# Attention output in the stick-breaking stage: four column ranges of the PSUM accumulator, paired evacuation and a four-part staging buffer

A Trainium2 kernel in raw Bass, reviewed for correctness before it was run.

## The reference

~~~python
import math
import jax, jax.numpy as jnp
from jax import lax
import numpy as np
D_MODEL = 1024
BATCH = 1
SEQ = 2048
DEPTH = 1
SSM_WIDTH = D_MODEL // 2
SSM_GROUP = 16
SSM_GROUPS = SSM_WIDTH // SSM_GROUP
SSM_STATE = 64
SB_HEAD_DIM = 64
SB_WIDTH = D_MODEL // 2
SB_HEADS = SB_WIDTH // SB_HEAD_DIM
MIX_WIDTH = SSM_WIDTH + SB_WIDTH
IN_WIDTH = SSM_WIDTH + 3 * SB_WIDTH
Q_BLOCK = 128
MEM_LEN = 256
XA_HEADS = 4
XA_HEAD_DIM = 128
XA_WIDTH = XA_HEADS * XA_HEAD_DIM
D_FF = 4 * D_MODEL
NORM_EPS = 1e-6
DT_MIN = 1e-3
DT_MAX = 1e-1
kernel_name = "hymba_s5_stickbreaking_block"
def rmsnorm(x, g):
    xf = x.astype(jnp.float32)
    xf = xf * lax.rsqrt(jnp.mean(xf * xf, axis=-1, keepdims=True) + NORM_EPS)
    return (xf * g.astype(jnp.float32)).astype(x.dtype)
def _linear_recurrence_combine(left, right):
    a_l, b_l = left
    a_r, b_r = right
    return a_r * a_l, a_r * b_l + b_r
def s5_mixer(u, a_re, a_im, log_dt, b_re, b_im, c_re, c_im, d_skip, w_glu):
    bsz, seq, _ = u.shape
    f32 = jnp.float32
    uf = u.astype(f32).reshape(bsz, seq, SSM_GROUPS, SSM_GROUP)
    lam = lax.complex(a_re.astype(f32), a_im.astype(f32))
    dt = jnp.exp(log_dt.astype(f32))[:, None]
    a_bar = jnp.exp(lam * dt)
    b = lax.complex(b_re.astype(f32), b_im.astype(f32))
    b_bar = ((a_bar - 1.0) / lam)[..., None] * b
    c = lax.complex(c_re.astype(f32), c_im.astype(f32))
    bu = jnp.einsum('bsgc,gpc->bsgp', uf.astype(jnp.complex64), b_bar)
    a_seq = jnp.broadcast_to(a_bar[None, None], (1, seq, SSM_GROUPS, SSM_STATE))
    _, states = lax.associative_scan(_linear_recurrence_combine, (a_seq, bu), axis=1)
    y = jnp.einsum('bsgp,gcp->bsgc', states, c).real + d_skip.astype(f32).reshape(SSM_GROUPS, SSM_GROUP) * uf
    y = jax.nn.gelu(y.reshape(bsz, seq, SSM_WIDTH))
    y = y * jax.nn.sigmoid(y @ w_glu.astype(f32))
    return y.astype(u.dtype)
def stick_breaking_attention(q, k, v):
    bsz, seq, h, dh = q.shape
    nblk = seq // Q_BLOCK
    scale = dh ** -0.5
    qb = q.reshape(bsz, nblk, Q_BLOCK, h, dh).transpose(1, 0, 2, 3, 4)
    key_pos = jnp.arange(seq)
    def block(args):
        qi, i = args
        logits = jnp.einsum('bqhd,bkhd->bhqk', qi, k, preferred_element_type=jnp.float32) * scale
        q_pos = i * Q_BLOCK + jnp.arange(Q_BLOCK)
        mask = key_pos[None, :] < q_pos[:, None]
        log_beta = jax.nn.log_sigmoid(logits)
        log_1m_beta = jnp.where(mask, jax.nn.log_sigmoid(-logits), 0.0)
        after = lax.cumsum(log_1m_beta, axis=3, reverse=True) - log_1m_beta
        w = jnp.where(mask, jnp.exp(log_beta + after), 0.0)
        return jnp.einsum('bhqk,bkhd->bqhd', w.astype(v.dtype), v)
    out = lax.map(block, (qb, jnp.arange(nblk)))
    return out.transpose(1, 0, 2, 3, 4).reshape(bsz, seq, h, dh)
def memory_cross_attention(h, mem_n, w_q, w_kv, g_q, g_k, w_o):
    bsz, seq, _ = h.shape
    mlen = mem_n.shape[1]
    q = (h @ w_q).reshape(bsz, seq, XA_HEADS, XA_HEAD_DIM)
    kv = mem_n @ w_kv
    k = kv[..., :XA_WIDTH].reshape(bsz, mlen, XA_HEADS, XA_HEAD_DIM)
    v = kv[..., XA_WIDTH:].reshape(bsz, mlen, XA_HEADS, XA_HEAD_DIM)
    q = rmsnorm(q, g_q)
    k = rmsnorm(k, g_k)
    scores = jnp.einsum('bqhd,bkhd->bhqk', q, k, preferred_element_type=jnp.float32) * (XA_HEAD_DIM ** -0.5)
    p = jax.nn.softmax(scores, axis=-1).astype(v.dtype)
    o = jnp.einsum('bhqk,bkhd->bqhd', p, v).reshape(bsz, seq, XA_WIDTH)
    return o @ w_o
def setup_inputs(seed: int = 0) -> dict:
    key = jax.random.key(seed)
    ks = jax.random.split(key, 32)
    def nrm(k, shape, scale):
        return jax.random.normal(k, shape, jnp.float32) * scale
    def gain(k, shape):
        return 1.0 + 0.01 * jax.random.normal(k, shape, jnp.float32)
    L = DEPTH
    n = jnp.arange(SSM_STATE, dtype=jnp.float32)
    return {
        "x": nrm(ks[0], (BATCH, SEQ, D_MODEL), 1.0),
        "mem": nrm(ks[1], (BATCH, MEM_LEN, D_MODEL), 1.0),
        "g_mix": gain(ks[2], (L, D_MODEL)),
        "w_in": nrm(ks[3], (L, D_MODEL, IN_WIDTH), D_MODEL ** -0.5),
        "ssm_a_re": -0.5 + 0.01 * jax.random.normal(ks[4], (L, SSM_GROUPS, SSM_STATE), jnp.float32),
        "ssm_a_im": jnp.pi * n + 0.01 * jax.random.normal(ks[5], (L, SSM_GROUPS, SSM_STATE), jnp.float32),
        "ssm_log_dt": jax.random.uniform(ks[6], (L, SSM_GROUPS), jnp.float32, math.log(DT_MIN), math.log(DT_MAX)),
        "ssm_b_re": nrm(ks[7], (L, SSM_GROUPS, SSM_STATE, SSM_GROUP), (2 * SSM_GROUP) ** -0.5),
        "ssm_b_im": nrm(ks[8], (L, SSM_GROUPS, SSM_STATE, SSM_GROUP), (2 * SSM_GROUP) ** -0.5),
        "ssm_c_re": nrm(ks[9], (L, SSM_GROUPS, SSM_GROUP, SSM_STATE), 0.5),
        "ssm_c_im": nrm(ks[10], (L, SSM_GROUPS, SSM_GROUP, SSM_STATE), 0.5),
        "ssm_d": nrm(ks[11], (L, SSM_WIDTH), 1.0),
        "ssm_w_glu": nrm(ks[12], (L, SSM_WIDTH, SSM_WIDTH), SSM_WIDTH ** -0.5),
        "sb_g_q": gain(ks[13], (L, SB_HEAD_DIM)),
        "sb_g_k": gain(ks[14], (L, SB_HEAD_DIM)),
        "g_out_ssm": gain(ks[15], (L, SSM_WIDTH)),
        "g_out_sb": gain(ks[16], (L, SB_WIDTH)),
        "w_out": nrm(ks[17], (L, MIX_WIDTH, D_MODEL), MIX_WIDTH ** -0.5),
        "g_xa": gain(ks[18], (L, D_MODEL)),
        "g_mem": gain(ks[19], (L, D_MODEL)),
        "xa_w_q": nrm(ks[20], (L, D_MODEL, XA_WIDTH), D_MODEL ** -0.5),
        "xa_w_kv": nrm(ks[21], (L, D_MODEL, 2 * XA_WIDTH), D_MODEL ** -0.5),
        "xa_g_q": gain(ks[22], (L, XA_HEAD_DIM)),
        "xa_g_k": gain(ks[23], (L, XA_HEAD_DIM)),
        "xa_w_o": nrm(ks[24], (L, XA_WIDTH, D_MODEL), XA_WIDTH ** -0.5),
        "g_mlp": gain(ks[25], (L, D_MODEL)),
        "w_up": nrm(ks[26], (L, D_MODEL, D_FF), D_MODEL ** -0.5),
        "w_down": nrm(ks[27], (L, D_FF, D_MODEL), D_FF ** -0.5),
    }
def reference(x, mem, g_mix, w_in, ssm_a_re, ssm_a_im, ssm_log_dt, ssm_b_re, ssm_b_im,
              ssm_c_re, ssm_c_im, ssm_d, ssm_w_glu, sb_g_q, sb_g_k, g_out_ssm, g_out_sb,
              w_out, g_xa, g_mem, xa_w_q, xa_w_kv, xa_g_q, xa_g_k, xa_w_o, g_mlp, w_up, w_down):
    bsz, seq, _ = x.shape
    for l in range(DEPTH):
        h = rmsnorm(x, g_mix[l])
        proj = h @ w_in[l]
        u = proj[..., :SSM_WIDTH]
        q = proj[..., SSM_WIDTH:SSM_WIDTH + SB_WIDTH].reshape(bsz, seq, SB_HEADS, SB_HEAD_DIM)
        k = proj[..., SSM_WIDTH + SB_WIDTH:SSM_WIDTH + 2 * SB_WIDTH].reshape(bsz, seq, SB_HEADS, SB_HEAD_DIM)
        v = proj[..., SSM_WIDTH + 2 * SB_WIDTH:].reshape(bsz, seq, SB_HEADS, SB_HEAD_DIM)
        y_ssm = s5_mixer(u, ssm_a_re[l], ssm_a_im[l], ssm_log_dt[l], ssm_b_re[l], ssm_b_im[l],
                         ssm_c_re[l], ssm_c_im[l], ssm_d[l], ssm_w_glu[l])
        q = rmsnorm(q, sb_g_q[l])
        k = rmsnorm(k, sb_g_k[l])
        y_sb = stick_breaking_attention(q, k, v).reshape(bsz, seq, SB_WIDTH)
        y = jnp.concatenate([rmsnorm(y_ssm, g_out_ssm[l]), rmsnorm(y_sb, g_out_sb[l])], axis=-1)
        x = x + y @ w_out[l]
        h = rmsnorm(x, g_xa[l])
        mem_n = rmsnorm(mem, g_mem[l])
        x = x + memory_cross_attention(h, mem_n, xa_w_q[l], xa_w_kv[l], xa_g_q[l], xa_g_k[l], xa_w_o[l])
        h = rmsnorm(x, g_mlp[l])
        x = x + jnp.square(jax.nn.relu(h @ w_up[l])) @ w_down[l]
    return x
_drawn_inputs = setup_inputs
def setup_inputs(seed=0):
    import zlib
    import numpy as np
    out = dict(_drawn_inputs(seed))
    spreads = {}
    factors = {'g_mix': 6.438,
     'ssm_a_re': 8.0,
     'sb_g_q': 8.0,
     'sb_g_k': 8.0,
     'g_out_ssm': 8.0,
     'g_out_sb': 8.0,
     'g_xa': 8.0,
     'g_mem': 8.0,
     'xa_g_q': 8.0,
     'xa_g_k': 8.0,
     'g_mlp': 7.411}
    for name, (base, spread) in spreads.items():
        noise = np.random.default_rng([zlib.crc32(name.encode()), seed]).standard_normal(out[name].shape)
        drawn = base * np.exp(spread * noise) if base else spread * noise
        out[name] = __import__('jax').numpy.asarray(drawn.astype(out[name].dtype))
    for name, factor in factors.items():
        out[name] = (out[name] * factor).astype(out[name].dtype)
    return out
~~~

## The kernel before

This version passed the check below.

Parts that the change does not touch are left out, as marked.

~~~python
import math
from contextlib import ExitStack, contextmanager
from concourse import mybir
F32 = mybir.dt.float32
F32R = mybir.dt.float32r
BF16 = mybir.dt.bfloat16
I32 = mybir.dt.int32
ALU = mybir.AluOpType
ACT = mybir.ActivationFunctionType
AX_X = mybir.AxisListType.X
P = 128
BANK = 512
D_MODEL = 1024
SEQ = 2048
SSM_WIDTH = 512
SSM_GROUP = 16
SSM_GROUPS = 32
SSM_STATE = 64
HEADS = 8
HEAD = 64
SB_WIDTH = HEADS * HEAD
MEM = 256
XA_HEADS = 4
XA_HEAD = 128
XA_WIDTH = XA_HEADS * XA_HEAD
D_FF = 4096
EPS = 1e-6
KC = D_MODEL // P
SUB = P // SSM_GROUP
CHUNKS = SEQ // SUB
DMA = 16
# ... lines 32 to 39 left out
def semaphores(nc, prefix):
    used = []
    def sem(name):
        used.append(nc.alloc_semaphore(name=prefix + name))
# ... lines 44 to 66 left out
RSQRT_LINKS = 12
# ... lines 68 to 72 left out
class ScanInputs:
    LOADS = 12
    def __init__(self, sem, small, spare, a_re, a_im, log_dt, b_re, b_im, c_re, c_im):
        G, PC, C = SSM_GROUPS, SSM_STATE, SSM_GROUP
# ... lines 77 to 85 left out
    def load(self, sp):
        for part, src in enumerate(self.a):
            for copy in range(2):
                sp.dma_start(self.a_rows[:, part, copy, :], src).then_inc(self.params_in, DMA)
        sp.dma_start(self.dt, self.log_dt.partition_broadcast(P)).then_inc(self.params_in, DMA)
        for h in range(2):
# ... lines 92 to 94 left out
        for part, src in enumerate((self.c[0], self.c[1], self.c[0])):
            sp.dma_start(self.c_rows[:, :, part, :], src.rearrange("(s g) c p -> (g c) s p", s=4)).then_inc(self.params_in, DMA)
def input_projection(nc, spare, scan, x, g_mix, w_in, g_q, g_k, u_dram, q_dram, k_dram, v_dram):
    ROWS = 256
    STEPS = SEQ // ROWS
    with ExitStack() as ctx:
        def sb(name, shape, dt=F32):
            return ctx.enter_context(nc.sbuf_tensor("p_" + name, shape, dt))
        def ps(name, shape):
            return ctx.enter_context(nc.psum_tensor("p_" + name, shape, F32))
# ... lines 105 to 116 left out
        RAW = len(w_raw)
# ... lines 118 to 151 left out
        ACT_TALLIES = [squared, h_hi, qk_squared, qk_hi, copied]
        DVE_TALLIES = [normed, h_lo, qk_normed, qk_lo]
        POOL_TALLIES = [qk_gained]
        PE_TALLIES = [h_turned, product, qk_turned]
        SYNC_TALLIES = qk_stored + v_stored + u_stored
        block = ctx.enter_context(nc.Block())
        W_PIECES = 16
# ... lines 159 to 165 left out
        def _(sp):
# ... lines 167 to 185 left out
            def body(c, b, more):
# ... lines 187 to 191 left out
                def store_qk(m):
                    row = c * ROWS + m % 2 * P
                    dram = (q_dram, k_dram)[m // 2].rearrange("(i a) d t -> a d i t", a=2)
                    sp.wait_ge(qk_lo.sem, qk_lo.at(c, m + 1))
                    for part, src in enumerate((q_hi, q_lo)):
                        for a in range(2):
                            sp.dma_start(dram[a, part * HEAD:(part + 1) * HEAD, :, row:row + P],
                                         src[a * HEAD:(a + 1) * HEAD, m % 2, :, :]).then_inc(qk_stored[m % 2].sem, DMA)
                def store_v(j):
                    row = c * ROWS + j * P
# ... lines 202 to 225 left out
        def _(pool):
# ... lines 227 to 230 left out
            def body(c, b, more):
                for m in range(4):
                    pool.wait_ge(qk_normed.sem, qk_normed.at(c, m + 1))
                    view = qn[:, m % 2, :].rearrange("p (h d) -> p h d", h=HEADS)
                    gain = gq_row[:, m // 2, None, :].to_broadcast([P, HEADS, HEAD])
                    pool.tensor_tensor(view, view, gain, ALU.mult).then_inc(qk_gained.sem, 1)
            steps(pool, body)
# ... lines 238 to 311 left out
        def _(dve):
# ... lines 313 to 339 left out
            def norm_qk(c, j):
                for n in (2 * j, 2 * j + 1):
                    dve.wait_ge(qk_squared.sem, qk_squared.at(c, n + 1))
                    link(dve.tensor_reduce(qstat[:, 0, (n % 2) * HEADS:(n % 2 + 1) * HEADS],
                                           sq[:, n % 2, :].rearrange("p (h d) -> p h d", h=HEADS), AX_X, ALU.add))
                rsqrt_mean(dve, link, qstat[:, 0, :], HEAD, qstat[:, 1, :], qstat[:, 2, :], qstat[:, 3, :])
                for n in (2 * j, 2 * j + 1):
                    dve.wait_ge(qk_turned.sem, qk_turned.at(c - 1, n + 3) if n < 2 else qk_turned.at(c, n - 1))
                    scale = qstat[:, 2, (n % 2) * HEADS:(n % 2 + 1) * HEADS]
                    dve.tensor_tensor(qn[:, n % 2, :].rearrange("p (h d) -> p h d", h=HEADS),
                                      acc[ACC(c_par, n)][:, :].rearrange("p (h d) -> p h d", h=HEADS),
                                      scale[:, :, None].to_broadcast([P, HEADS, HEAD]), ALU.mult
                                      ).then_inc(qk_normed.sem, 1)
            def low_qk(c, m):
# ... lines 354 to 356 left out
            LINKS = RSQRT_LINKS + 2 * (2 + RSQRT_LINKS)
# ... lines 358 to 379 left out
        def _(pe):
# ... lines 381 to 403 left out
            def rows_product(c, b, n):
                j, kind = n % 2, n // 2
                await_bank(c, n)
                pe.wait_ge(w_split, 4 * (kind + 1))
                cols = slice(SSM_WIDTH * (kind + 1), SSM_WIDTH * (kind + 2))
                rows = slice(j * P, (j + 1) * P)
                out = acc[ACC(b, n)][:, :]
                for k in range(KC):
# ... lines 412 to 415 left out
            def feature_product(c, b, f):
                await_bank(c, 6 + f)
                pe.wait_ge(w_split, W_PIECES)
                cols = slice(f * P, (f + 1) * P)
                out = acc[ACC(b, 6 + f)][:, 0:ROWS]
                for k in range(KC):
# ... lines 422 to 449 left out
def W_PIECE(n):
    part = (n // 4 + 1) % 4
    return 2 * (n % 4), slice(part * 512, (part + 1) * 512)
def ACC(parity, n):
    return (10 * parity + n) % 4
# ... lines 455 to 459 left out
        cuts = [tiles * n // parts * P for n in range(parts + 1)]
        for n in range(parts - 1, -1, -1):
            units.append((i, cuts[n], cuts[n + 1], n == parts - 1, n == 0))
    return units
def stick_breaking(nc, q_dram, k_dram, v_dram, yt_dram, ahead):
    BLOCKS = SEQ // P
    HALF = SEQ // 2
    STEPS = HEADS // 2
    SCALE = HEAD ** -0.5
    WIDE = 512
    UNITS = attention_units()
    SLOTS = [(s, a, *u) for s in range(STEPS) for u in UNITS for a in range(2)]
    N = len(SLOTS)
    PER_STEP = N // STEPS
    ZS, ONS, WS, WTS = 5, 6, 6, 8
    LEAD, TURN_LAG, ACT_LAG, DVE_LAG, GATHER_LAG, Y_LAG = 4, 3, 7, 5, 7, 9
    with ExitStack() as ctx:
        def sb(name, shape, dt=F32):
            return ctx.enter_context(nc.sbuf_tensor("a_" + name, shape, dt))
        sem = ctx.enter_context(semaphores(nc, "a_"))
        q2 = [sb(f"q2_{a}", [P, SEQ], F32R) for a in range(2)]
        k2_hi = [[sb(f"k2_hi{a}{r}", [P, HALF], F32R) for r in range(3)] for a in range(2)]
        k2_lo = [[sb(f"k2_lo{a}{r}", [P, HALF], F32R) for r in range(3)] for a in range(2)]
        v = [[sb(f"v{a}{r}", [P, BLOCKS * HEAD // 2]) for r in range(3)] for a in range(2)]
        ident = sb("ident", [P, P])
        ident16 = sb("ident16", [P, P], BF16)
        never16 = sb("never16", [P, P], BF16)
        yt = sb("yt", [P, 2, BANK])
        on = [sb(f"on{b}", [P, WIDE]) for b in range(ONS)]
        left = [[sb(f"left{a}{b}", [P, SEQ + 1]) for b in range(2)] for a in range(2)]
        w = [sb(f"w{b}", [P, WIDE]) for b in range(WS)]
        wt = [sb(f"wt{b}", [P, WIDE // P, P]) for b in range(WTS)]
        one = sb("one", [P, 1])
        z_ps = [ctx.enter_context(nc.psum_tensor(f"a_ps_z{b}", [P, WIDE], F32)) for b in range(ZS)]
        wt_ps = [ctx.enter_context(nc.psum_tensor(f"a_ps_wt{b}", [P, BANK], F32)) for b in range(2)]
        y_ps = ctx.enter_context(nc.psum_tensor("a_ps_y", [P, BANK], F32))
        ahead_loaded = sem("ahead_loaded")
        constants = sem("constants")
        ones_ready = sem("ones_ready")
        q_loaded = [sem(f"q_loaded{h}") for h in range(2)]
        k_loaded = [sem(f"k_loaded{h}") for h in range(2)]
        v_loaded = [sem(f"v_loaded{h}") for h in range(2)]
        begin_loaded = [sem(f"begin_loaded{a}") for a in range(2)]
        y_stored = [sem(f"y_stored{h}") for h in range(2)]
        scored = sem("scored")
        sig_on = sem("sig_on")
        sig_off = sem("sig_off")
        scanned = sem("scanned")
        weighed = sem("weighed")
        turned = sem("turned")
        copied_a = sem("copied_a")
        copied_d = sem("copied_d")
        pairs_gathered = sem("pairs_gathered")
        y_copied = sem("y_copied")
        groups = [(m, t0, min(4, (s[4] - s[3]) // P - t0)) for m, s in enumerate(SLOTS)
                  for t0 in range(0, (s[4] - s[3]) // P, 4)]
        first_group = [next(i for i, g in enumerate(groups) if g[0] == m) for m in range(N)] + [len(groups)]
        by_act = [g % 3 != 2 for g in range(len(groups))]
        acts_before = [sum(by_act[:g]) for g in range(len(groups) + 1)]
        blocks_of = [s * BLOCKS + i for s, a, i, *_ in SLOTS]
        final_slot = [max(m for m in range(N) if blocks_of[m] == n) for n in range(STEPS * BLOCKS)]
        block = ctx.enter_context(nc.Block())
        def wait(eng, of, count):
            if count > 0:
                eng.wait_ge(of, count)
        def wait_gathered(eng, slots):
            wait(eng, pairs_gathered, (slots + 1) // 2)
        def wait_copied(eng, g):
            wait(eng, copied_a, acts_before[g + 1])
            wait(eng, copied_d, g + 1 - acts_before[g + 1])
        def load_begin(eng, a, cols, done_q, done_k):
            eng.dma_start(q2[a][:, cols].bitcast(F32), q_dram[a, :, cols]).then_inc(done_q, DMA)
            for dst, part in ((k2_hi[a][0], 0), (k2_lo[a][0], 1)):
                for copy in range(2):
                    eng.dma_start(dst[copy * HEAD:(copy + 1) * HEAD, cols].bitcast(F32),
                                  k_dram[a, part * HEAD:(part + 1) * HEAD, cols]).then_inc(done_k, DMA)
        @block.sync
        def _(sp):
            def load_half(s, half):
                cols = slice(half * HALF, (half + 1) * HALF)
                r = (2 * s + half) % 3
                if s > 0:
                    scores_of_q = final_slot[(s - 1) * BLOCKS + (BLOCKS // 2 - 1 if half == 0 else BLOCKS - 1)] + 1
                    wait(sp, scored, scores_of_q)
                for a in range(2):
                    sp.dma_start(q2[a][:, cols].bitcast(F32), q_dram[2 * s + a, :, cols]).then_inc(q_loaded[half], DMA)
                step_out = s - 1 if half else s - 2
                wait(sp, scored, (step_out + 1) * PER_STEP)
                for a in range(2):
                    for dst, part in ((k2_hi[a][r], 0), (k2_lo[a][r], 1)):
                        for copy in range(2):
                            sp.dma_start(dst[copy * HEAD:(copy + 1) * HEAD, :].bitcast(F32),
                                         k_dram[2 * s + a, part * HEAD:(part + 1) * HEAD, cols]).then_inc(k_loaded[half], DMA)
                wait_gathered(sp, (step_out + 1) * PER_STEP)
                for a in range(2):
                    h = 2 * s + a
                    sp.dma_start(v[a][r][:, :].rearrange("p (i d) -> p i d", d=HEAD),
                                 v_dram[cols, h * HEAD:(h + 1) * HEAD].rearrange("(i p) d -> p i d", p=P)).then_inc(v_loaded[half], DMA)
            def store_half(s, half):
                for part in (2 * half, 2 * half + 1):
                    wait(sp, y_copied, s * BLOCKS + (part + 1) * 4)
                    sp.dma_start(yt_dram[s * P:(s + 1) * P, part * BANK:(part + 1) * BANK], yt[:, part % 2, :]
                                 ).then_inc(y_stored[part % 2], DMA)
            load_begin(sp, 0, slice(0, BANK), begin_loaded[0], begin_loaded[0])
            for a in range(2):
                sp.dma_start(v[a][0][:, :].rearrange("p (i d) -> p i d", d=HEAD),
                             v_dram[0:HALF, a * HEAD:(a + 1) * HEAD].rearrange("(i p) d -> p i d", p=P)
                             ).then_inc(v_loaded[0], DMA)
            for a in range(2):
                load_begin(sp, a, slice(BANK, HALF), q_loaded[0], k_loaded[0])
            load_half(0, 1)
            ahead.load_first(sp, ahead_loaded)
            for s in range(STEPS):
                store_half(s, 0)
                if s + 1 < STEPS:
                    load_half(s + 1, 0)
                    load_half(s + 1, 1)
                else:
                    sp.wait_ge(y_stored[0], (2 * s + 1) * DMA)
                    ahead.load_ys(sp, yt_dram, ahead_loaded)
                store_half(s, 1)
            sp.wait_ge(ahead_loaded, ahead.FIRST_LOADS * DMA)
            for part in range(2):
                sp.wait_ge(y_stored[part], 2 * STEPS * DMA)
        @block.gpsimd
        def _(pool):
            fill_identity(pool, ident[:, :], constants)
            pool.wait_ge(constants, 2)
            pool.tensor_copy(ident16[:, :], ident[:, :]).then_inc(constants, 1)
            pool.memset(never16[:, :], 0.0).then_inc(constants, 1)
            pool.wait_ge(constants, 4)
            pool.affine_select(out=never16[:, :], in_=never16[:, :], compare_op=ALU.is_gt, fill=-1e30, base=0,
                               pattern=[[-1, P]], channel_multiplier=1).then_inc(constants, 1)
            for m, (s, a, i, k0, k1, first, last) in enumerate(SLOTS):
                at = SEQ - (i + 1) * P
                pool.wait_ge(scanned, m + 1)
                pool.wait_ge(sig_on, m + 1)
                if m >= WS:
                    pool.wait_ge(turned, first_group[m - WS + 1])
# ... lines 599 to 601 left out
        def _(act):
            load_begin(act, 1, slice(0, BANK), begin_loaded[1], begin_loaded[1])
            def sigmoids(m):
                s, a, i, k0, k1, first, last = SLOTS[m]
                z = z_ps[m % ZS][:, 0:k1 - k0]
                act.wait_ge(scored, m + 1)
# ... lines 608 to 611 left out
            def copies(m):
                for g in range(first_group[m], first_group[m + 1]):
                    if by_act[g]:
# ... lines 615 to 617 left out
                        act.activation(wt[m % WTS][:, t0:t0 + n, :], wt_ps[g % 2][:, 0:n * P].rearrange("p (t q) -> p t q", q=P),
                                       ACT.Copy).then_inc(copied_a, 1)
            for m in range(N + ACT_LAG):
                if m < N:
                    sigmoids(m)
                if m >= ACT_LAG:
                    copies(m - ACT_LAG)
        @block.vector
        def _(dve):
# ... lines 627 to 631 left out
            def scan(m):
                s, a, i, k0, k1, first, last = SLOTS[m]
                at = SEQ - (i + 1) * P
                dve.wait_ge(sig_off, m + 1)
                if blocks_of[m] >= 2:
                    dve.wait_ge(weighed, final_slot[blocks_of[m] - 2] + 1)
                if not first:
                    wait(dve, scanned, m - 1)
                dve.tensor_tensor_scan(left[a][i % 2][:, at + k0:at + k1][:, ::-1], z_ps[m % ZS][:, 0:k1 - k0][:, ::-1],
                                       one[:, 0:1].to_broadcast([P, k1 - k0]),
                                       1.0 if first else left[a][i % 2][:, at + k1:at + k1 + 1],
                                       ALU.mult, ALU.bypass).then_inc(scanned, 1)
            def copies(m):
                for g in range(first_group[m], first_group[m + 1]):
                    if not by_act[g]:
                        _, t0, n = groups[g]
                        dve.wait_ge(turned, g + 1)
                        wait_gathered(dve, m - WTS + 1)
                        dve.tensor_copy(wt[m % WTS][:, t0:t0 + n, :],
                                        wt_ps[g % 2][:, 0:n * P].rearrange("p (t q) -> p t q", q=P)
                                        ).then_inc(copied_d, 1)
            def copy_y(m):
                s, a, i, k0, k1, first, last = SLOTS[m]
                if last and a == 1:
                    part = s * 4 + i // 4
                    wait_gathered(dve, m + 1)
                    wait(dve, y_stored[part % 2], part // 2 * DMA)
                    dve.tensor_copy(yt[:, part % 2, i % 4 * P:(i % 4 + 1) * P], y_ps[:, 0:P]
                                    ).then_inc(y_copied, 1)
            for m in range(N + Y_LAG):
                if m >= Y_LAG:
                    copy_y(m - Y_LAG)
                if DVE_LAG <= m < N + DVE_LAG:
                    copies(m - DVE_LAG)
                if m < N:
                    scan(m)
        @block.tensor
        def _(pe):
            pe.wait_ge(constants, 5)
            def score(m):
                s, a, i, k0, k1, first, last = SLOTS[m]
                if s == 0 and i == 0:
                    pe.wait_ge(begin_loaded[a], 5 * DMA)
                elif i == (BANK // P if s == 0 else 0) or i == BLOCKS // 2 and first:
                    half = i // (BLOCKS // 2)
                    pe.wait_ge(q_loaded[half], (s + 1) * 2 * DMA)
                    pe.wait_ge(k_loaded[half], (s + 1) * 8 * DMA)
                wait(pe, scanned, m - ZS + 1)
                c0 = k0
                while c0 < k1:
                    c1 = min(c0 + BANK - (c0 - k0) % BANK, k1, (c0 // HALF + 1) * HALF)
                    r = (2 * s + c0 // HALF) % 3
                    cols = slice(c0 % HALF, c0 % HALF + c1 - c0)
                    out = z_ps[m % ZS][:, c0 - k0:c1 - k0]
                    diagonal = first and c1 == k1
# ... lines 687 to 696 left out
                pe.wait_ge(weighed, m + 1)
                for g in range(first_group[m], first_group[m + 1]):
                    _, t0, n = groups[g]
                    if g >= 2:
                        wait_copied(pe, g - 2)
                    for t in range(n):
                        mm = pe.transpose(wt_ps[g % 2][:, t * P:(t + 1) * P], w[m % WS][:, (t0 + t) * P:(t0 + t + 1) * P],
                                          ident[:, :])
                    mm.then_inc(turned, 1)
            def gather(m):
                s, _, i, k0, k1, first, last = SLOTS[m]
                wait_copied(pe, first_group[m + 2] - 1)
                if first:
                    if i in (0, BLOCKS // 2):
                        pe.wait_ge(v_loaded[i // (BLOCKS // 2)], (s + 1) * 2 * DMA)
                    wait(pe, y_copied, blocks_of[m])
                tiles = (k1 - k0) // P
                for t in range(tiles):
                    tile = k0 // P + t
                    half, row = tile // (BLOCKS // 2), tile % (BLOCKS // 2)
                    cols = slice(row * HEAD, (row + 1) * HEAD)
                    for a in range(2):
                        mm = pe.matmul(y_ps[a * HEAD:(a + 1) * HEAD, 0:P], v[a][(2 * s + half) % 3][:, cols],
                                       wt[(m + a) % WTS][:, t, :], start=(first and t == 0), stop=(last and t == tiles - 1))
                mm.then_inc(pairs_gathered, 1)
            for m in range(LEAD):
                score(m)
            for m in range(N + GATHER_LAG):
                if m + LEAD < N:
                    score(m + LEAD)
                if TURN_LAG <= m < N + TURN_LAG:
                    turn(m - TURN_LAG)
                if m > GATHER_LAG and (m - GATHER_LAG) % 2:
                    gather(m - GATHER_LAG - 1)
def ssm_scan(nc, small, scan, u_dram, y_dram, mem, g_mem, w_kv, g_q, g_k, kt_dram, mv_dram):
    PC = SSM_STATE
    G = SSM_GROUPS
    C = SSM_GROUP
    PAIRS = G // 2
    LO = 64
    ROUND = 12582912.0
    US, TS, VS, SS, RS = 3, 4, 3, 3, 3
    MT = MEM // P
    H = XA_HEADS
    with ExitStack() as ctx:
        def sb(name, shape, dt=F32):
            return ctx.enter_context(nc.sbuf_tensor("s_" + name, shape, dt))
        def ps(name, shape):
            return ctx.enter_context(nc.psum_tensor("s_ps_" + name, shape, F32))
# ... lines 746 to 776 left out
        grid = tables[:, :, :].rearrange("p i f -> p (i f)")
        part = [sb(f"part{level}", [P, 2, 2, 2, LO << level]) for level in range(2)]
        tilted = [b_in[:, i, :, :].rearrange("p (a g) c -> p a (g c)", a=2) for i in range(2)]
        sigma = [sb(f"sigma{i}", [P, 2, CHUNKS]) for i in range(SS)]
# ... lines 781 to 784 left out
        j_ps = [ps(f"j{i}", [P, BANK]) for i in range(2)]
        y_ps = [ps(f"y{i}", [P, BANK]) for i in range(2)]
        o_ps = [ps("o", [P, BANK]), v_ps[2]]
        u_flat = u[:, :, :, :].rearrange("p s g n -> p (s g n)")
# ... lines 789 to 791 left out
        mv = u_flat[:, 5120:6144].rearrange("p (j f) -> p j f", j=MT)
        kn = part[1][:, :, :, :, :].rearrange("p a b c n -> p (a b c n)").rearrange("p (i d) -> p i d", d=XA_HEAD)
        k_junk = part[1][:, :, :, :, :].rearrange("p a b c n -> p (a b c n)")
        k_raw = mat_in[:, :, :].rearrange("p (k a) s -> p k (a s)", k=KC)
        v_raw = mat_within[:, :, :].rearrange("p (k a) s -> p k (a s)", k=KC)
# ... lines 797 to 800 left out
        kstat = sb("kstat", [P, 4, MT * H])
        turned_mem = ((y_ps[0], y_ps[1]), (o_ps[0], j_ps[0]))
        key_ps = (j_ps[1], j_ps[0])
        value_ps = (y_ps[0], y_ps[1])
        turned_keys = (o_ps[0], j_ps[1])
        mem_in = sem("mem_in")
# ... lines 807 to 852 left out
        y_made = sem("y_made")
        y_copied = sem("y_copied")
        y_stored = [sem(f"y_stored{i}") for i in range(2)]
        block = ctx.enter_context(nc.Block())
        @block.sync
        def _(sp):
# ... lines 859 to 887 left out
            for p in range(PAIRS):
                if p == 4 * (4 - US):
                    load_u(US)
                sp.wait_ge(y_copied, p + 1)
                for i in range(2):
                    g = 2 * p + i
                    sp.dma_start(y_dram[g * C:(g + 1) * C, :, :].rearrange("c l n -> l c n"), y[p % 2][:, i, :]
                                 ).then_inc(y_stored[p % 2], DMA)
            for b in range(2):
                sp.wait_ge(y_stored[b], PAIRS * DMA)
        @block.gpsimd
        def _(pool):
# ... lines 900 to 915 left out
            def grow(p, level):
                t, m = table[p % TS], LO << level
                pool.wait_ge(part_ready[level], 4 * p + 4)
                by_s, by_c = part[level][:, :, 0, :, :], part[level][:, :, 1, :, :]
                pool.tensor_tensor(t[:, 0, :, m:2 * m], by_c[:, 0, :, :], by_s[:, 1, :, :], ALU.subtract).then_inc(grown, 1)
                pool.tensor_tensor(t[:, 1, :, m:2 * m], by_c[:, 1, :, :], by_s[:, 0, :, :], ALU.add).then_inc(grown, 1)
# ... lines 922 to 944 left out
        def _(act):
# ... lines 946 to 964 left out
            def copy_in(n):
                act.wait_ge(in_turned, n + 1)
                groups = slice(4 * n, 4 * n + 4)
                bank = j_ps[n % 2][:, :].rearrange("p (g s) -> p g s", g=4)
                act.activation(mat_in[:, groups, :], bank, ACT.Copy).then_inc(in_copied, 1)
                act.activation(mat_in_j[:, groups, 0:PC], bank[:, :, PC:P], ACT.Copy).then_inc(in_copied, 1)
                act.activation(mat_in_j[:, groups, PC:P], bank[:, :, 0:PC], ACT.Copy, scale=-1.0).then_inc(in_copied, 1)
            def parts(p, level):
# ... lines 973 to 985 left out
                for i in range(2):
                    g = 2 * p + i
                    src = t[:, :, i, 0:m] if level else low[:, :, g, :]
                    for by, x in ((0, 1), (1, 0)):
                        act.activation(part[level][:, :, by, i, :], src, ACT.Copy, scale=turn[:, x, g:g + 1]
                                       ).then_inc(part_ready[level], 1)
            def copy_y(p):
                act.wait_ge(y_made, p + 1)
                if p >= 2:
                    act.wait_ge(y_stored[p % 2], p // 2 * 2 * DMA)
                act.activation(y[p % 2][:, :, :], y_ps[p % 2][:, :].rearrange("p (g n) -> p g n", g=2),
                               ACT.Copy).then_inc(y_copied, 1)
            for i in range(MT * H):
                act.wait_ge(keys_made, i // H + 1)
# ... lines 1000 to 1016 left out
            for n in range(G // 4):
                act.wait_ge(kern_made, n + 1)
                act.activation(kern[:, 4 * n:4 * n + 4, :], y_ps[n % 2][0:C, :].rearrange("p (g s) -> p g s", g=4),
                               ACT.Copy).then_inc(kern_copied, 1)
            for n in range(G // 4):
# ... lines 1022 to 1036 left out
        def _(dve):
# ... lines 1038 to 1189 left out
            dve.engine_nop().then_inc(low_ready, 1)
            def two(bank):
                return bank[:, :].rearrange("p (g n) -> p g n", g=2)
            def tilt(p):
# ... lines 1194 to 1197 left out
                if p >= 2:
                    dve.wait_ge(added, p - 1)
                dve.tensor_tensor(tilted[p % 2][:, :, :], two(j_ps[p % 2]), t[:, 1, :, :], ALU.mult).then_inc(tilted_j, 1)
                dve.tensor_tensor(two(v_ps[p % VS]), two(v_ps[p % VS]), t[:, 0, :, :], ALU.mult).then_inc(tilted_v, 1)
            def add(p):
                dve.wait_ge(tilted_j, p + 1)
                dve.wait_ge(tilted_v, p + 1)
                dve.tensor_tensor(two(v_ps[p % VS]), two(v_ps[p % VS]), tilted[p % 2][:, :, :], ALU.add).then_inc(added, 1)
            def scan(p):
                dve.wait_ge(added, p + 1)
# ... lines 1208 to 1231 left out
        def _(pe):
# ... lines 1233 to 1291 left out
            def make_y(p):
                pe.wait_ge(rotated, p + 1)
                pe.wait_ge(rotated_d, p + 1)
                if p >= 2:
                    pe.wait_ge(y_copied, p - 1)
                for i in range(2):
                    g = 2 * p + i
# ... lines 1299 to 1329 left out
TWO_PI_MID = 0.0019350051879882812
TWO_PI_LOW = 2 * math.pi - 6.28125 - TWO_PI_MID
class MixInputs:
    ROWS = 512
    TILES = ROWS // P
    NF = SSM_WIDTH // P
    NCH = ROWS // SUB
    RAW = 4
    W_SB, W_GLU = 4, 2
    def __init__(self, nc, ctx, small, h_raw, x, u_dram, y_ssm_dram, d_skip, w_glu, g_ssm, g_sb, w_out):
        def sb(name, *shape):
            return ctx.enter_context(nc.sbuf_tensor("n_" + name, [P, *shape], F32))
# ... lines 1342 to 1369 left out
    def load_first(self, sp, done):
# ... lines 1371 to 1377 left out
        for j in range(self.FIRST_ROWS):
            self.load_x(sp, 0, j, done)
    def load_ys(self, sp, yt_dram, done):
        sp.dma_start(self.ys[:, :, :], yt_dram[:, 0:self.ROWS].rearrange("(f p) r -> p f r", p=P)).then_inc(done, DMA)
    FIRST_ROWS = 2
    FIRST_LOADS = 2 * NF + 3 + RAW + FIRST_ROWS + 1
class CrossInputs:
    RAW = 4
    TILES = 4
    AHEAD = 3
# ... lines 1388 to 1402 left out
def mix_heads(nc, first, yt_dram, x1_dram, cross):
    ROWS, TILES, NF, RAW = first.ROWS, first.TILES, first.NF, first.RAW
    W_SB, W_GLU = first.W_SB, first.W_GLU
    STEPS = SEQ // ROWS
    PRODUCTS = 2 * TILES
    with ExitStack() as ctx:
        def sb(name, shape, dt=F32):
            return ctx.enter_context(nc.sbuf_tensor("m_" + name, shape, dt))
        def ps(name, shape):
            return ctx.enter_context(nc.psum_tensor("m_ps_" + name, shape, F32))
# ... lines 1413 to 1467 left out
        ACT_TALLIES = [gelued, g_high, gated, y2_squared, y2_high, ys_squared, ys_high]
        DVE_TALLIES = [skipped, y2_ready, y2_low, y2_normed, ys_normed, ys_low, added]
        PE_TALLIES = [glued, y2_summed, ys_summed, made]
        block = ctx.enter_context(nc.Block())
        POOL_TALLIES = [g_low, y2_folded, ys_folded]
        W_PIECES = W_GLU + KC
# ... lines 1474 to 1482 left out
        def _(sp):
# ... lines 1484 to 1512 left out
            for c in range(STEPS):
# ... lines 1514 to 1523 left out
                for j in range(TILES):
# ... lines 1525 to 1527 left out
                    sp.dma_start(x1_dram[row:row + P, :], xt[:, j, :]
                                 ).then_inc(cross.x1_stored if last else stored[j].sem, DMA)
                    if j and more:
                        load_x(c + 1, j - 1)
# ... lines 1532 to 1628 left out
        def _(dve):
# ... lines 1630 to 1658 left out
            LINKS = 2 * (1 + RSQRT_LINKS)
# ... lines 1660 to 1779 left out
class UpInputs:
    ROWS = 1024
    FB = 256
    SLOTS = 4
    READY = 8
    ONE, TWO, SIX, SEVEN, FOUR, FIVE, THREE = range(7)
    def __init__(self, nc, ctx, small, h_raw, x2_dram, x2_sums, g_mlp, w_up):
        def sb(name, shape, dt=F32):
            return ctx.enter_context(nc.sbuf_tensor("h_" + name, shape, dt))
        KH = KC // 2
# ... lines 1790 to 1819 left out
    def load_up(self, sp, b, done):
        sp.dma_start(self.raw, self.w_up[:, b * self.FB:(b + 1) * self.FB].rearrange("(k p) f -> p k f", p=P)).then_inc(done, DMA)
    def load_sums(self, sp, first, last, done):
        sp.dma_start(self.stat[:, 0, first:last], self.x2_sums[:, first:last]).then_inc(done, DMA)
    def load_rows(self, sp, n, slot, done):
        sp.dma_start(self.xr[:, slot, :], self.x2_dram[n * P:(n + 1) * P, :]).then_inc(done, DMA)
    def stats(self, dve, link, first, last):
        s = [self.stat[:, i, first:last] for i in range(4)]
        rsqrt_mean(dve, link, s[0], D_MODEL, s[1], s[2], s[3])
# ... lines 1829 to 1837 left out
def cross_attention(nc, cross, x1_dram, kt_dram, mv_dram, g_xa, w_q, w_o, x2_dram, x2_sums, up):
    TILES = cross.TILES
    STEPS = SEQ // (P * TILES)
    H = XA_HEADS
    SCALE = XA_HEAD ** -0.5
    MT = MEM // P
    RAW = cross.RAW
    TRAIL = 2
    with ExitStack() as ctx:
        def sb(name, shape, dt=F32):
            return ctx.enter_context(nc.sbuf_tensor("x_" + name, shape, dt))
        def ps(name, shape):
            return ctx.enter_context(nc.psum_tensor("x_ps_" + name, shape, F32))
# ... lines 1851 to 1897 left out
        UP_FIRST, UP_SECOND = (up.ONE, up.TWO, up.SIX), (up.SEVEN, up.FIVE, up.FOUR)
        UP_ORDER = UP_FIRST + UP_SECOND + (up.THREE,)
# ... lines 1900 to 1913 left out
        TWOS = range(0, KC, 2)
        PIECES = [("q", k) for k in TWOS] + [("o", k) for k in range(H)]
        NP = KC // 2
# ... lines 1917 to 1944 left out
        LINKS = TILES * (1 + 2 + RSQRT_LINKS - 1 + 1 + 1)
# ... lines 1946 to 1953 left out
        def _(sp):
# ... lines 1955 to 1972 left out
            T = STEPS * TILES
# ... lines 1974 to 2332 left out
def mlp(nc, up, x2_dram, w_down, a_dram, out):
    ROWS = up.ROWS
    CHUNKS2 = SEQ // ROWS
    TILES = ROWS // P
    FB = up.FB
    BLOCKS = D_FF // FB
    ALL = CHUNKS2 * BLOCKS
    LAST = ALL - 1
    DEPTH = KC * P
    TOKENS = FB
    DOWN_BLOCKS = SEQ // TOKENS
    DOWN = [ALL + i * DOWN_BLOCKS for i in range(D_FF // DEPTH)]
    END = ALL + len(DOWN) * DOWN_BLOCKS
    BOUNDS = [0, BLOCKS] + DOWN
    KH = KC // 2
    ONE, TWO, SIX, SEVEN, FOUR, FIVE, THREE = range(7)
    PRODUCTS = 7
    with ExitStack() as ctx:
        def sb(name, shape, dt=F32):
            return ctx.enter_context(nc.sbuf_tensor("f_" + name, shape, dt))
        def ps(name, shape):
            return ctx.enter_context(nc.psum_tensor("f_ps_" + name, shape, F32))
# ... lines 2355 to 2361 left out
        PS_A, PS_B, PS_C, PS_D = (b[:, :] for b in bank)
        OUT_BANK = {ONE: PS_A, TWO: PS_B, SIX: PS_C, SEVEN: PS_D, FOUR: PS_A, FIVE: PS_B, THREE: PS_C}
# ... lines 2364 to 2374 left out
        W_SRC, W_SUMS = up.W_SRC, up.W_SUMS
# ... lines 2376 to 2382 left out
        H_SRC = [{ONE: H11, TWO: H21, SIX: T2[c], SEVEN: T3, FOUR: T4[c], FIVE: T1[c], THREE: H22} for c in range(len(BOUNDS))]
        H_SUMS = [{SEVEN: 3, FOUR: 5, FIVE: 6}] + [{SEVEN: 1, SIX: 2, FOUR: 3, FIVE: 4}] * (len(BOUNDS) - 1)
        LOWS = [{ONE: 1, TWO: 2, SIX: 4, SEVEN: 5, FOUR: 6, FIVE: 7, THREE: 8}]
# ... lines 2386 to 2410 left out
        GROWN = [grown[i] for i in (0, 1, 2, 2)]
        block = ctx.enter_context(nc.Block())
        TURN_FROM, TURN_TO = 1, TILES
# ... lines 2414 to 2432 left out
        BOUNDARY = {}
# ... lines 2434 to 2439 left out
        def _(sp):
# ... lines 2441 to 2451 left out
            def load_a(b):
                i, t = divmod(b - ALL, DOWN_BLOCKS)
                if b == DOWN[0]:
                    for s in stored:
                        sp.wait_ge(s.sem, s.at(BLOCKS - 1, DMA))
                if b == DOWN[0] + BLOCKS * FB // DEPTH:
                    for s in stored:
# ... lines 2459 to 2814 left out
def decoder_block(nc, t, out):
    def scratch(name, *shape):
        return nc.dram_tensor(name, shape, F32).ap()
# ... lines 2818 to 2829 left out
    with nc.sbuf_tensor("small", [P, 480], F32) as small:
        with nc.sbuf_tensor("spare", [P, 2, 1024], F32) as spare, semaphores(nc, "s_") as sem:
# ... lines 2832 to 2835 left out
        with nc.sbuf_tensor("h_raw", [P, KC, 1024], F32) as h_raw, ExitStack() as cross_ctx:
# ... lines 2837 to 2847 left out
INPUTS = ("x", "mem", "g_mix", "w_in", "ssm_a_re", "ssm_a_im", "ssm_log_dt", "ssm_b_re", "ssm_b_im", "ssm_c_re",
          "ssm_c_im", "ssm_d", "ssm_w_glu", "sb_g_q", "sb_g_k", "g_out_ssm", "g_out_sb", "w_out", "g_xa", "g_mem",
          "xa_w_q", "xa_w_kv", "xa_g_q", "xa_g_k", "xa_w_o", "g_mlp", "w_up", "w_down")
def kernel(**inputs):
# ... lines 2852 to 2856 left out
    for name in INPUTS:
        a = np.ascontiguousarray(inputs[name])
        arrays[f"in_{name}"] = a
        tensors[name] = nc.dram_tensor(f"in_{name}", a.shape, mybir.dt.from_np(a.dtype), kind="ExternalInput").ap()[0]
    out = nc.dram_tensor("out", (1, SEQ, D_MODEL), F32, kind="ExternalOutput").ap()
# ... lines 2862 to 2865 left out
~~~

## The change

The stick-breaking stage accumulates each query block's output in one PSUM bank but used only its first 128 columns, so the tensor engine had to wait for every block to be copied out before starting the next. The change gives block `i` the column range `i % 4` of that bank and copies two finished blocks with one vector instruction. The tensor engine can then run ahead by up to a pair of blocks. The staging tile `yt` and the `y_stored` semaphores grow to four, one per 512-column part. `Y_LAG` rises to 11 so that the vector engine does not stall on the copy.

~~~diff
--- before.py
+++ after.py
@@ -471,9 +471,9 @@
     SLOTS = [(s, a, *u) for s in range(STEPS) for u in UNITS for a in range(2)]
     N = len(SLOTS)
     PER_STEP = N // STEPS
     ZS, ONS, WS, WTS = 5, 6, 6, 8
-    LEAD, TURN_LAG, ACT_LAG, DVE_LAG, GATHER_LAG, Y_LAG = 4, 3, 7, 5, 7, 9
+    LEAD, TURN_LAG, ACT_LAG, DVE_LAG, GATHER_LAG, Y_LAG = 4, 3, 7, 5, 7, 11
     with ExitStack() as ctx:
         def sb(name, shape, dt=F32):
             return ctx.enter_context(nc.sbuf_tensor("a_" + name, shape, dt))
         sem = ctx.enter_context(semaphores(nc, "a_"))
@@ -483,9 +483,9 @@
         v = [[sb(f"v{a}{r}", [P, BLOCKS * HEAD // 2]) for r in range(3)] for a in range(2)]
         ident = sb("ident", [P, P])
         ident16 = sb("ident16", [P, P], BF16)
         never16 = sb("never16", [P, P], BF16)
-        yt = sb("yt", [P, 2, BANK])
+        yt = sb("yt", [P, 4, BANK])
         on = [sb(f"on{b}", [P, WIDE]) for b in range(ONS)]
         left = [[sb(f"left{a}{b}", [P, SEQ + 1]) for b in range(2)] for a in range(2)]
         w = [sb(f"w{b}", [P, WIDE]) for b in range(WS)]
         wt = [sb(f"wt{b}", [P, WIDE // P, P]) for b in range(WTS)]
@@ -499,9 +499,9 @@
         q_loaded = [sem(f"q_loaded{h}") for h in range(2)]
         k_loaded = [sem(f"k_loaded{h}") for h in range(2)]
         v_loaded = [sem(f"v_loaded{h}") for h in range(2)]
         begin_loaded = [sem(f"begin_loaded{a}") for a in range(2)]
-        y_stored = [sem(f"y_stored{h}") for h in range(2)]
+        y_stored = [sem(f"y_stored{part}") for part in range(4)]
         scored = sem("scored")
         sig_on = sem("sig_on")
         sig_off = sem("sig_off")
         scanned = sem("scanned")
@@ -556,11 +556,11 @@
                     sp.dma_start(v[a][r][:, :].rearrange("p (i d) -> p i d", d=HEAD),
                                  v_dram[cols, h * HEAD:(h + 1) * HEAD].rearrange("(i p) d -> p i d", p=P)).then_inc(v_loaded[half], DMA)
             def store_half(s, half):
                 for part in (2 * half, 2 * half + 1):
-                    wait(sp, y_copied, s * BLOCKS + (part + 1) * 4)
-                    sp.dma_start(yt_dram[s * P:(s + 1) * P, part * BANK:(part + 1) * BANK], yt[:, part % 2, :]
-                                 ).then_inc(y_stored[part % 2], DMA)
+                    wait(sp, y_copied, (s * BLOCKS + (part + 1) * 4) // 2)
+                    sp.dma_start(yt_dram[s * P:(s + 1) * P, part * BANK:(part + 1) * BANK], yt[:, part, :]
+                                 ).then_inc(y_stored[part], DMA)
             load_begin(sp, 0, slice(0, BANK), begin_loaded[0], begin_loaded[0])
             for a in range(2):
                 sp.dma_start(v[a][0][:, :].rearrange("p (i d) -> p i d", d=HEAD),
                              v_dram[0:HALF, a * HEAD:(a + 1) * HEAD].rearrange("(i p) d -> p i d", p=P)
@@ -574,14 +574,14 @@
                 if s + 1 < STEPS:
                     load_half(s + 1, 0)
                     load_half(s + 1, 1)
                 else:
-                    sp.wait_ge(y_stored[0], (2 * s + 1) * DMA)
+                    sp.wait_ge(y_stored[0], STEPS * DMA)
                     ahead.load_ys(sp, yt_dram, ahead_loaded)
                 store_half(s, 1)
             sp.wait_ge(ahead_loaded, ahead.FIRST_LOADS * DMA)
-            for part in range(2):
-                sp.wait_ge(y_stored[part], 2 * STEPS * DMA)
+            for part in range(4):
+                sp.wait_ge(y_stored[part], STEPS * DMA)
         @block.gpsimd
         def _(pool):
             fill_identity(pool, ident[:, :], constants)
             pool.wait_ge(constants, 2)
@@ -651,14 +651,14 @@
                                         wt_ps[g % 2][:, 0:n * P].rearrange("p (t q) -> p t q", q=P)
                                         ).then_inc(copied_d, 1)
             def copy_y(m):
                 s, a, i, k0, k1, first, last = SLOTS[m]
-                if last and a == 1:
-                    part = s * 4 + i // 4
+                if last and a == 1 and i % 2:
+                    part = i // 4
+                    two = slice((i % 4 - 1) * P, (i % 4 + 1) * P)
                     wait_gathered(dve, m + 1)
-                    wait(dve, y_stored[part % 2], part // 2 * DMA)
-                    dve.tensor_copy(yt[:, part % 2, i % 4 * P:(i % 4 + 1) * P], y_ps[:, 0:P]
-                                    ).then_inc(y_copied, 1)
+                    wait(dve, y_stored[part], s * DMA)
+                    dve.tensor_copy(yt[:, part, two], y_ps[:, two]).then_inc(y_copied, 1)
             for m in range(N + Y_LAG):
                 if m >= Y_LAG:
                     copy_y(m - Y_LAG)
                 if DVE_LAG <= m < N + DVE_LAG:
@@ -708,16 +708,16 @@
                 wait_copied(pe, first_group[m + 2] - 1)
                 if first:
                     if i in (0, BLOCKS // 2):
                         pe.wait_ge(v_loaded[i // (BLOCKS // 2)], (s + 1) * 2 * DMA)
-                    wait(pe, y_copied, blocks_of[m])
+                    wait(pe, y_copied, (blocks_of[m] - 2) // 2)
                 tiles = (k1 - k0) // P
                 for t in range(tiles):
                     tile = k0 // P + t
                     half, row = tile // (BLOCKS // 2), tile % (BLOCKS // 2)
                     cols = slice(row * HEAD, (row + 1) * HEAD)
                     for a in range(2):
-                        mm = pe.matmul(y_ps[a * HEAD:(a + 1) * HEAD, 0:P], v[a][(2 * s + half) % 3][:, cols],
+                        mm = pe.matmul(y_ps[a * HEAD:(a + 1) * HEAD, i % 4 * P:(i % 4 + 1) * P], v[a][(2 * s + half) % 3][:, cols],
                                        wt[(m + a) % WTS][:, t, :], start=(first and t == 0), stop=(last and t == tiles - 1))
                 mm.then_inc(pairs_gathered, 1)
             for m in range(LEAD):
                 score(m)
~~~

## The check

The check is the build for the chip, then a run in the instruction-level simulator with its race detector on. The run must end, and the outputs must be finite and agree with the reference within bounds. The ways it can end:

A. it passes
B. a data race: two accesses to the same memory (SBUF, PSUM or DRAM) that nothing orders, a PSUM bank conflict among them
C. a semaphore race: a wait that different increments can meet, or an increment or clear that is not ordered with a wait and can change what the wait sees
D. deadlock or hang: instructions wait on each other for ever, whether the build finds the cycle, the simulator stops, or the run times out
E. NaN or inf turns up in an output or on the way
F. wrong values: finite, but they differ from the reference by more than the check allows
G. a read of memory that was never written or still holds another tile's data, or an access out of bounds
H. the build refuses the kernel: no space, an operand or instruction that the hardware rules do not allow, or a check of the builder such as low-precision accumulation
I. the chip stops the program with an error

## The review, before the run

**`y_ps`, the riskiest place.** PE writes it in `gather`, and DVE reads it in `copy_y`. Before the change, `wait(pe, y_copied, blocks_of[m])` meant that no matmul entered the bank until every earlier block had been copied. Now the wait is `(blocks_of[m] - 2) // 2` and counts pairs.

By bytes this is right. Block 2j waits for j-1 pair copies, so pair j-2, which used the same two column ranges, is already out. Block 2j+1 waits for the same count. Blocks 0 and 1 give -1, and `wait` skips that.

By bank it is not exclusive. `y_ps` is `[P, BANK]` fp32, which is exactly one 2 KiB bank. While DVE reads `y_ps[:, two]` for pair j-1, PE may write block 2j or 2j+1 into the other half of the same bank, on the same partitions. The Trainium skill's page "PSUM — Partial Sum Buffer" says that two engines in one bank and quadrant collide even at disjoint columns, and that the guard must be per bank.

A trace, taking one unit for each of blocks 0 to 3 (at most four tiles each):
- Slots 0–1 are block 0, 2–3 block 1, 4–5 block 2 and 6–7 block 3.
- `copy_y(3)` reads columns 0:256. It runs at DVE trip 14, after `scan(13)`, and waits for `pairs_gathered >= 2`.
- `gather(4)` writes columns 256:384 at PE trip 12. Its `y_copied` count is (2-2)//2 = 0, so there is no wait. `wait_copied` reaches only DVE `copies(5)` at trip 10, and `score(16)` needs only `scanned >= 12`.
- `gather(6)` writes 384:512 at PE trip 14. Its count is (3-2)//2 = 0. `score(18)` needs `scanned >= 14`, and that increment comes just before `copy_y(3)` on DVE.
- In the other direction, DVE through trip 13 needs `turn(8)` at PE trip 11 and nothing from `gather(4)`.

So neither instruction is ordered before the other, and the timing makes them close to simultaneous. The pattern repeats for later pairs. The larger `Y_LAG` pushes the copy further into the following gathers.

The other PSUM handoffs visible in this stage keep a bank to one engine at a time. `z_ps` is released by `scanned` and `wt_ps` by `wait_copied(pe, g - 2)`.

**Written bits.** `start=` clears bits over the whole bank in the written quadrants. Blocks are gathered one after another, so only finished blocks lose their bits, and their data stays. The two `a` halves use partitions 0–63 and 64–127, which are separate quadrants. Values are safe.

**`y_copied`.** There is one increment per odd block, 8 per step and 32 in all. `store_half` waits for 8s + 2(part+1), which is correct.

**`y_stored`.** Each part gets one store per step. DVE waits for `s * DMA` before overwriting that part. The final waits and the wait before `load_ys` are `STEPS * DMA` = 64, which is the total. `load_ys` reads only part 0's columns.

**Indices.** `two` is 0:256 for i % 4 = 1 and 256:512 for i % 4 = 3, the same in `yt` and `y_ps`, and it matches the matmul's `i % 4 * P`. All of `yt[:, part, :]` is written before its store.

**Deadlock.** A gather starting at slot p needs a copy of slot p-5 or earlier, done by DVE trip p+6, while the gather is at PE trip p+8. That DVE trip needs nothing later from PE. The SP queue stores step s-1's parts 2 and 3 before step s needs those buffers again. The DVE loop runs to N+10, so the last `copy_y` happens.

**Space.** `yt` grows by 4 KiB per partition. This stage's listed tiles come to about 157 KiB, plus 32 KiB of `h_raw` and the look-ahead inputs. The allocations of the latter are not shown, so a small chance of overflow remains.

Least trusted: the relaxed `wait(pe, y_copied, (blocks_of[m] - 2) // 2)` against `dve.tensor_copy(yt[:, part, two], y_ps[:, two])`. The main way this still passes is a detector that compares bytes only and not banks.

A 0.22, B 0.65, C 0.01, D 0.02, E 0.01, F 0.02, G 0.01, H 0.05, I 0.01.

Forecast: B

## The result

The version failed with a data race.

~~~text
PsumBankConflict: PSUM bank conflict (core 0): PE WRITE(a_ps_y) and the earlier DVE READ(a_ps_y) both use PSUM bank 7, partitions 0-31, and nothing orders them: the earlier instruction is DVE instruction #739 and engine PE is only synchronized with DVE instructions through #735. Two engines may not access one 2048-byte PSUM bank within the same 32-partition quadrant at the same time, reads included and whether or not their bytes overlap (here partitions 0-127 on DVE and 0-63 on PE): the bank is one single-ported RAM per partition and the hardware does not arbitrate. On trn2 the NEFF runs to completion and NRT reports TRAINIUM_NC_ERROR_TYPE_PSUM_COLLISION (NRT_EXEC_COMPLETED_WITH_ERR, code 1004), a colliding read can return corrupted data and a colliding Activation or DVE write is mostly dropped; measured for every pairing of a PE write, an Activation read or write and a DVE read or write in one block, clean across quadrants and across banks. Order the two with a semaphore wait, or put them on different banks. (neuron-cc's scheduler fences such pairs, in a pass concourse does not run; Tile serializes the accesses to each PSUM bank.)
Prior Instruction I-8109 : DVE TensorCopy wait:S[a_pairs_gathered]>=2 out=[dt.float32@a_yt_set:[[2048, 128], [1, 256]]] in=[dt.float32@a_ps_y_set:[[512, 128], [1, 256]]]  update:S[a_y_copied]++1
Current Instruction I-9747 :  PE Matmult wait:S[a_copied_d]>=2 out=[dt.float32@a_ps_y_set+256:[[512, 64], [1, 128]]] in=[dt.float32@a_wt4_set:[[512, 128], [1, 128]], dt.float32@a_v00_set:[[512, 128], [1, 64]]] start_tensor_calc=True stop_tensor_calc=False tile_size=(128, 64) tile_position=(0, 0) 
  Fil
~~~

## The repair

A later version passed the same check. Against the failing version:

~~~diff
--- before.py
+++ after.py
@@ -466,19 +466,19 @@
     HALF = SEQ // 2
     STEPS = HEADS // 2
     SCALE = HEAD ** -0.5
     WIDE = 512
     UNITS = attention_units()
     SLOTS = [(s, a, *u) for s in range(STEPS) for u in UNITS for a in range(2)]
     N = len(SLOTS)
     PER_STEP = N // STEPS
     ZS, ONS, WS, WTS = 5, 6, 6, 8
-    LEAD, TURN_LAG, ACT_LAG, DVE_LAG, GATHER_LAG, Y_LAG = 4, 3, 7, 5, 7, 11
+    LEAD, TURN_LAG, ACT_LAG, DVE_LAG, GATHER_LAG, Y_LAG = 4, 3, 7, 5, 7, 9
     with ExitStack() as ctx:
         def sb(name, shape, dt=F32):
             return ctx.enter_context(nc.sbuf_tensor("a_" + name, shape, dt))
         sem = ctx.enter_context(semaphores(nc, "a_"))
         q2 = [sb(f"q2_{a}", [P, SEQ], F32R) for a in range(2)]
         k2_hi = [[sb(f"k2_hi{a}{r}", [P, HALF], F32R) for r in range(3)] for a in range(2)]
         k2_lo = [[sb(f"k2_lo{a}{r}", [P, HALF], F32R) for r in range(3)] for a in range(2)]
         v = [[sb(f"v{a}{r}", [P, BLOCKS * HEAD // 2]) for r in range(3)] for a in range(2)]
         ident = sb("ident", [P, P])
@@ -651,19 +651,19 @@
                                         wt_ps[g % 2][:, 0:n * P].rearrange("p (t q) -> p t q", q=P)
                                         ).then_inc(copied_d, 1)
             def copy_y(m):
                 s, a, i, k0, k1, first, last = SLOTS[m]
                 if last and a == 1 and i % 2:
                     part = i // 4
                     two = slice((i % 4 - 1) * P, (i % 4 + 1) * P)
                     wait_gathered(dve, m + 1)
                     wait(dve, y_stored[part], s * DMA)
-                    dve.tensor_copy(yt[:, part, two], y_ps[:, two]).then_inc(y_copied, 1)
+                    dve.tensor_copy(yt[:, part, two], y_ps[:, 0:2 * P]).then_inc(y_copied, 1)
             for m in range(N + Y_LAG):
                 if m >= Y_LAG:
                     copy_y(m - Y_LAG)
                 if DVE_LAG <= m < N + DVE_LAG:
                     copies(m - DVE_LAG)
                 if m < N:
                     scan(m)
         @block.tensor
         def _(pe):
@@ -703,26 +703,27 @@
                         mm = pe.transpose(wt_ps[g % 2][:, t * P:(t + 1) * P], w[m % WS][:, (t0 + t) * P:(t0 + t + 1) * P],
                                           ident[:, :])
                     mm.then_inc(turned, 1)
             def gather(m):
                 s, _, i, k0, k1, first, last = SLOTS[m]
                 wait_copied(pe, first_group[m + 2] - 1)
                 if first:
                     if i in (0, BLOCKS // 2):
                         pe.wait_ge(v_loaded[i // (BLOCKS // 2)], (s + 1) * 2 * DMA)
-                    wait(pe, y_copied, (blocks_of[m] - 2) // 2)
+                    if i % 2 == 0:
+                        wait(pe, y_copied, blocks_of[m] // 2)
                 tiles = (k1 - k0) // P
                 for t in range(tiles):
                     tile = k0 // P + t
                     half, row = tile // (BLOCKS // 2), tile % (BLOCKS // 2)
                     cols = slice(row * HEAD, (row + 1) * HEAD)
                     for a in range(2):
-                        mm = pe.matmul(y_ps[a * HEAD:(a + 1) * HEAD, i % 4 * P:(i % 4 + 1) * P], v[a][(2 * s + half) % 3][:, cols],
+                        mm = pe.matmul(y_ps[a * HEAD:(a + 1) * HEAD, i % 2 * P:(i % 2 + 1) * P], v[a][(2 * s + half) % 3][:, cols],
                                        wt[(m + a) % WTS][:, t, :], start=(first and t == 0), stop=(last and t == tiles - 1))
                 mm.then_inc(pairs_gathered, 1)
             for m in range(LEAD):
                 score(m)
             for m in range(N + GATHER_LAG):
                 if m + LEAD < N:
                     score(m + LEAD)
                 if TURN_LAG <= m < N + TURN_LAG:
                     turn(m - TURN_LAG)
~~~

## Which parts matter

Each of these was run through the same check:

- only the part of the repair at lines 475 to 475 (from `LEAD, TURN_LAG, ACT_LAG, DVE_LAG, GATHER_LAG, Y_LAG = 4, 3, 7, 5, 7, 1`) of the failing version: failed with a data race, as before
- only the part of the repair at lines 660 to 660 (from `dve.tensor_copy(yt[:, part, two], y_ps[:, two]).then_inc(y_copied, 1)`) of the failing version: failed with a data race, as before
- only the part of the repair at lines 712 to 712 (from `wait(pe, y_copied, (blocks_of[m] - 2) // 2)`) of the failing version: passed the check
- only the part of the repair at lines 719 to 719 (from `mm = pe.matmul(y_ps[a * HEAD:(a + 1) * HEAD, i % 4 * P:(i % 4 + 1) * P`) of the failing version: failed with a data race, as before

## Why

The fault is the relaxed wait in `gather`, `wait(pe, y_copied, (blocks_of[m] - 2) // 2)`, beside the read `dve.tensor_copy(yt[:, part, two], y_ps[:, two])`. `y_ps` is `[P, BANK]` fp32, one whole PSUM bank. The new wait protects columns: it lets PE start a pair of blocks while DVE may still be copying the previous pair from the other half of the bank.

The message identifies the two instructions.
- The DVE copy waits for `a_pairs_gathered`>=2 and reads columns 0 to 255. That is `copy_y(3)`: `wait_gathered(dve, 4)` gives (4 + 1) // 2 = 2.
- The matmul writes `a_ps_y` at +256 on 64 partitions, with operands `wt4` and `v00` and its start flag set. That is the first matmul of `gather(4)`, for block 2: (4 + 0) % 8 = 4, and i % 4 = 2.
- Its wait `a_copied_d`>=2 fits `wait_copied(pe, first_group[6] - 1)` with one group per slot. Of groups 0 to 5, DVE copies 2 and 5.

For block 2 the `y_copied` count is (2 - 2) // 2 = 0, and `wait` drops a zero. What PE has waited for when it reaches `gather(4)` at its trip 12 is older. `score(16)`, earlier in that trip, asks for `scanned` >= 12, which is `scan(11)` at DVE trip 11. `copy_y(3)` opens DVE trip 14.

Between the two lie `scan(12)`, the DVE copy of group 8 and `scan(13)`, so `copy_y(3)` is the fourth instruction after `scan(11)`. That agrees with the message's #735 and #739, if waits are not numbered and slots 0 to 8 have one group each. `attention_units` is only partly printed, so this numbering is a fit rather than a proof.

The cure is the part at line 712, which passed by itself:

`if i % 2 == 0:`
`wait(pe, y_copied, blocks_of[m] // 2)`

Block 2j now waits for j pair copies, which is every earlier pair. Block 2j+1 needs no wait of its own, because it follows block 2j on PE and the copy of that pair waits for both through `wait_gathered(dve, m + 1)`. The bank therefore belongs to PE until the pair is gathered and to DVE until it is copied. This is a real ordering, not a way of hiding the accesses from the checker. The price is the run-ahead into the next pair.

The other parts do not touch the cause, and each alone failed as before.
- Line 475 (`Y_LAG` back to 9) moves the copy within the DVE program and adds no wait. `copy_y(3)` then opens DVE trip 12, still after `scan(11)`, so what PE has waited for at `gather(4)` still does not reach it.
- Line 660 (`y_ps[:, 0:2 * P]`) and line 719 (`i % 2 * P`) change which columns are used, in the same bank. They belong together, since the copy must read the columns that the matmuls wrote. With one pair alive at a time, two column ranges suffice, but the four-range layout also passed with line 712.

The message printed names one conflict. By the same arithmetic `gather(6)`, whose count is (3 - 2) // 2 = 0, is also free to meet `copy_y(3)`, but no run shows a later conflict. Keeping the run-ahead by giving alternate pairs separate banks is not run, and `z_ps`, `wt_ps` and `y_ps` already take all eight banks (5 + 2 + 1). Whether the return to a lag of 9 helps speed is not shown either.

## On a chip

Yes, when the two accesses overlap in time: the Trainium skill's PSUM page reports measured collisions between a PE write and a VectorE read of one bank and quadrant, disjoint columns included. The run then ends with status 1004 and the colliding read can return wrong data, so `yt` could be wrong. How often these two would meet on a chip is not shown.

## The review in hindsight

The forecast was right, and the reported pair is the one the review traced: `copy_y(3)` reading columns 0:256 against `gather(4)` writing 256:384. The deciding step was to separate "By bytes this is right" from "By bank it is not exclusive", and then to evaluate the new count at block 2, (2-2)//2 = 0. Checking the indirect orderings, `score(16)` through `scanned >= 12` and `wait_copied` through `copies(5)`, closed the chance that some other semaphore ordered the pair.

One remark was right but did not decide the result: "The larger `Y_LAG` pushes the copy further into the following gathers". At a lag of 9 `copy_y(3)` comes before `scan(12)`, so by the code `score(18)` would order it before `gather(6)`, but nothing would order it before `gather(4)`. Restoring the lag alone still raced, and keeping it with the stricter wait passed, so the lag was not the cause.

The 0.22 kept for a pass rested mainly on a checker that compares bytes only. Its own trace gave no other way through.

## What to carry to other kernels

When a PSUM tile is divided into column ranges so that one engine may write while another reads, check where the bank boundary lies. Ranges in one 2 KiB bank and the same quadrants need the same ordering as overlapping bytes. After a wait is relaxed, put the first few block numbers into the new count, and look for the first one whose count (here zero) is too small to cover a read that another engine still has to do. Then follow the remaining waits to see whether any reaches that read; changing a software lag adds no wait, but it moves the instruction past existing increments, so this has to be followed again after such a change.
